# A change to a kernel

A Trainium2 kernel in Tile. Each change is traced through the code before it is run; then its result is given, and at the end why.

## The inputs

From the reference program:

~~~python
D_MODEL = 1024
BATCH = 1
SEQ = 512
DEPTH = 1
HEAD_DIM = 64
NSA_HEADS = D_MODEL // 2 // HEAD_DIM
NSA_KV_GROUPS = 2
CMP_BLOCK = 32
CMP_STRIDE = 16
CMP_HIDDEN = 256
SEL_BLOCK = 64
SEL_TOPN = 16
NSA_WINDOW = 512
SWA_HEADS = D_MODEL // 2 // HEAD_DIM
SWA_KV_HEADS = 2
SWA_WINDOW = 128
REL_BUCKETS = 32
REL_MAX_DIST = 128
MEM_LEN = 256
XATTN_HEADS = 4
XATTN_HEAD_DIM = D_MODEL // XATTN_HEADS
D_FF = ((8 * D_MODEL // 3 + 127) // 128) * 128
NSA_WIDTH = NSA_HEADS * HEAD_DIM
NSA_KV_WIDTH = NSA_KV_GROUPS * HEAD_DIM
SWA_WIDTH = SWA_HEADS * HEAD_DIM
SWA_KV_WIDTH = SWA_KV_HEADS * HEAD_DIM
IN_WIDTH = NSA_WIDTH + 6 * NSA_KV_WIDTH + 3 * NSA_HEADS + SWA_WIDTH + 2 * SWA_KV_WIDTH + 2 * D_MODEL
Q_BLOCK = 128
EPS = 1e-6
NEG_INF = -1e30
FORCE = 1e4
kernel_name = 'hybrid_nsa_swa_sink_macaron_layer'
~~~

The reference program's inputs, by name, type and shape:

~~~text
x: float32 [1, 512, 1024]
mem: float32 [1, 256, 1024]
norm_ffn1: float32 [1, 1024]
w1_gate: float32 [1, 1024, 2816]
w1_up: float32 [1, 1024, 2816]
w1_down: float32 [1, 2816, 1024]
norm_mix: float32 [1, 1024]
w_in: float32 [1, 1024, 4120]
cmp_pe_k: float32 [1, 32, 64]
cmp_w1_k: float32 [1, 2048, 256]
cmp_w2_k: float32 [1, 256, 64]
cmp_pe_v: float32 [1, 32, 64]
cmp_w1_v: float32 [1, 2048, 256]
cmp_w2_v: float32 [1, 256, 64]
attn_sinks: float32 [1, 8]
rel_bias: float32 [32, 16]
w_up_a: float32 [1, 512, 1024]
w_up_b: float32 [1, 512, 1024]
w_out: float32 [1, 1024, 1024]
norm_xattn: float32 [1, 1024]
norm_mem: float32 [1, 1024]
w_xq: float32 [1, 1024, 1024]
w_xkv: float32 [1, 1024, 2048]
w_xo: float32 [1, 1024, 1024]
norm_ffn2: float32 [1, 1024]
w2_gate: float32 [1, 1024, 2816]
w2_up: float32 [1, 1024, 2816]
w2_down: float32 [1, 2816, 1024]
norm_final: float32 [1024]
~~~

## The kernel

This version passes the check below. Parts that the changes do not touch are left out, as marked.

~~~python
import math
from contextlib import ExitStack, contextmanager
import numpy as np
import concourse.bass as bass
import concourse.tile as tile
from concourse import mybir
from concourse._compat import with_exitstack
F32 = mybir.dt.float32
F32R = mybir.dt.float32r
AF = mybir.ActivationFunctionType
ALU = mybir.AluOpType
AX = mybir.AxisListType
PSUM = bass.MemoryType.PSUM
P = 128
D = 1024
S = 512
KT = D // P
NT = S // P
FF = 2816
FT = FF // P
MEM = 256
MT = MEM // P
NCMP = 31
EPS = 1e-6
NEG = -1e30
BIG = 3.0e38
SA = 912
FA = 1040
FB = 384
VC = 408
DOWN = (8, 8, 6)
OFF = (0, 128, 384, 768)
NB = 46
NE = 23
NSTD = {"1": 6, "2": 4}
PREP = {"1": (1, 3), "2": (0, 1)}
NEARLY = 4
AHEAD = 40
LB = 3
PB = 3
STEP = 512
SCALE_V = (128, 512)
QA = 4
QB0 = 14
QB = 2
UP0 = 2
UPD = 2
WA = 27
SLOT_A = "STSffTSfPSTSfPTffPfP"
SLOT_B = "fSSfTTSfffPP"
GRP = ((0,), (1,), (2, 3))
@with_exitstack
def hybrid_layer(ctx: ExitStack, tc: tile.TileContext, a: dict):
    nc = tc.nc
    class Engine:
        pinned = False
        def __init__(self, engine):
            self.engine = engine
        def __getattr__(self, name):
            call = getattr(self.engine, name)
            if not Engine.pinned:
                return call
            return lambda *args, **kw: tc.keep_in_program_order(call(*args, **kw))
    @contextmanager
    def ordered():
        Engine.pinned = True
        yield
        Engine.pinned = False
    V, A, T, SY, G = (Engine(e) for e in (nc.vector, nc.scalar, nc.tensor, nc.sync, nc.gpsimd))
    g = ctx.enter_context(tc.tile_pool(name="g", bufs=1))
    ps = ctx.enter_context(tc.tile_pool(name="ps", bufs=1, space=PSUM))
    def bank(tag):
        n = {"d": 3, "s": 2, "t": 2, "o": 1}[tag]
        return ps.tile([P, 512], F32, tag=tag, name=f"ps_{tag}", bufs=n)
    def f32(ap):
        return ap.bitcast(F32)
    def big(dt, name):
        return g.tile([P, S], dt, tag="B", name=name, bufs=NB)
    def raw_tile():
        return g.tile([P, 1024], F32, tag="wr", name="wr", bufs=3)
    def split(h, l, src):
        A.activation(h, src, AF.Copy)
        V.tensor_sub(l, src, f32(h))
    def wpair():
        return (g.tile([P, 1024], F32R, tag="wh", name="wh", bufs=2),
                g.tile([P, 1024], F32R, tag="wl", name="wl", bufs=2))
    def wload(src, cols=1024, step=STEP):
        raw = raw_tile()
        nc.sync.dma_start(raw[:, :cols], src)
        h, l = wpair()
        with tc.high_priority(offset=AHEAD):
            for c in range(0, cols, step):
                e = min(cols, c + step)
                split(h[:, c:e], l[:, c:e], raw[:, c:e])
        return h, l
    def dense_steps(out, chunks, mh, ml, first=None, step=STEP):
        total = 3 * sum(n for _, n in chunks)
        i = k = 0
        for src, n in chunks:
            h, l = first or wload(src, n * P, step)
            for kk in range(n):
                c = slice(kk * P, (kk + 1) * P)
                for w, m in ((h, mh[k]), (h, ml[k]), (l, mh[k])):
                    yield T.matmul(out, w[:, c], m, start=i == 0, stop=i == total - 1)
                    i += 1
                k += 1
    def dense(*args, **kw):
        for _ in dense_steps(*args, **kw):
            pass
    x = [big(F32, f"x{k}") for k in range(KT)]
    def load_x(k):
        nc.sync.dma_start(x[k], a["x"][k * P:(k + 1) * P, :])
    raw0 = [raw_tile(), raw_tile()]
    src0 = [a["w1_gate"][0], a["w1_up"][0]]
    gains = g.tile([P, 6 * KT], F32, name="gains")
    nc.scalar.dma_start(gains, a["gains"])
    def load_w(i, c0, c1):
        nc.sync.dma_start(raw0[i][:, c0:c1], src0[i][:, c0:c1])
    load_w(0, 0, 256)
    load_x(0)
    load_w(1, 0, 256)
    load_x(1)
    load_w(0, 256, 1024)
    load_x(2)
    load_w(1, 256, 1024)
    for k in range(3, KT):
        load_x(k)
    ident = g.tile([P, P], F32, name="ident")
    nc.gpsimd.dma_start(ident, a["ident"])
    pe = g.tile([P, 64], F32, name="pe")
    sinks = g.tile([P, 8], F32, name="sinks")
    rowm = g.tile([P, 1], F32, name="rowm")
    ones = g.tile([P, 1], F32, name="ones")
    V.memset(ones, 1.0)
    xh = [big(F32R, f"xh{k}") for k in range(KT)]
    xl = [big(F32R, f"xl{k}") for k in range(KT)]
    class Norm:
        def __init__(self, width, tag, nsq=1, tsq=None, tacc=None):
            self.tsq = tsq or ("sq" + tag, nsq)
            self.tacc = tacc or ("acc" + tag, 1)
            self.w = width
            self.n = width // P
            self.tag = tag
            self.acc = None
        def feed(self, pool, src):
            sq = pool.tile([P, self.w], F32, tag=self.tsq[0], name="sq", bufs=self.tsq[1])
            A.activation(sq[:, :self.w], src, AF.Square)
            if self.acc is None:
                self.acc = pool.tile([P, self.w], F32, tag=self.tacc[0], name="acc", bufs=self.tacc[1])
                V.tensor_copy(self.acc[:, :self.w], sq[:, :self.w])
            else:
                V.tensor_add(self.acc[:, :self.w], self.acc[:, :self.w], sq[:, :self.w])
        def sums(self):
            st = bank("t")
            for j in range(self.n):
                T.matmul(st[:, j:j + 1], self.acc[:, j * P:(j + 1) * P], ones, start=True, stop=True)
            return st
        def sums2(self, more, c0):
            st = bank("t")
            n = more.shape[1] // P
            for i, (src, o) in enumerate(((self.acc, c0), (more, 0))):
                for j in range(n):
                    T.matmul(st[:, j:j + 1], src[:, o + j * P:o + (j + 1) * P], ones,
                             start=i + j == 0, stop=i == 1, skip_group_check=True)
            return st
        def rstd(self, st, n):
            v = g.tile([P, NT], F32, tag="nv", name="nv", bufs=2)[:, :n]
            r = g.tile([P, NT], F32, tag="nr" + self.tag, name="nr", bufs=2)[:, :n]
            e = g.tile([P, NT], F32, tag="ne", name="ne", bufs=2)[:, :n]
            V.tensor_scalar(v, st[:, :n], 1.0 / D, EPS, op0=ALU.mult, op1=ALU.add)
            A.activation(e, v, AF.Sqrt)
            V.reciprocal(r, e)
            V.tensor_mul(e, r, v)
            V.scalar_tensor_tensor(e, e, -0.5, r, op0=ALU.mult, op1=ALU.mult)
            V.scalar_tensor_tensor(r, e, 1.5, r, op0=ALU.add, op1=ALU.mult)
            return r
        def finish(self):
            n = self.n
            r = self.rstd(self.sums(), n)
            bc = bank("t")
            for j in range(n):
                T.matmul(bc[:, j * P:(j + 1) * P], r[:, j:j + 1].to_broadcast([P, P]), ident,
                         start=True, stop=True)
            rb = g.tile([P, S], F32, tag="rb" + self.tag, name="rb", bufs=1)[:, :self.w]
            A.activation(rb, bc[:, :self.w], AF.Copy)
            self.r, self.rb = r, rb
            return self
    def gain(i, k):
        return gains[:, i * KT + k:i * KT + k + 1]
    def scale_split(h, l, src, gcol):
        A.activation(h, src, AF.Copy, scale=gcol)
        V.scalar_tensor_tensor(l, src, gcol, f32(h), op0=ALU.mult, op1=ALU.subtract)
    def ffn(pool, tag, nrm_in, gin, nrm, gi, first=None, hook=None, done=None):
        def ext(name, dt=F32):
            return pool.tile([P, S], dt, tag="E", name=name, bufs=NE)
        wsrc = {"g": a[f"w{tag}_gate"], "u": a[f"w{tag}_up"]}
        act, ah, al = [None] * FT, [None] * FT, [None] * FT
        def act_split(f):
            ah[f], al[f] = (big(F32R, n) if f < 15 else ext(n, F32R) for n in ("ah", "al"))
            split(ah[f], al[f], act[f])
        blk = {n: [None, None] for n in ("b11", "b21", "b22", "n1", "t3", "n2", "t4")}
        nstd = NSTD[tag]
        def halves(t):
            return t.rearrange("p (j c) -> p j c", j=2)
        def prepare(i):
            ys = []
            for z, k0 in (("h", 2 * i), ("l", 2 * i + 4)):
                y = pool.tile([P, 1024], F32, tag=("h2", "h4")[i] + z, name="y", bufs=1)
                for j in range(2):
                    V.scalar_tensor_tensor(y[:, j * S:(j + 1) * S], x[k0 + j], gain(gin, k0 + j), nrm_in.rb,
                                           op0=ALU.mult, op1=ALU.mult)
                ys.append(halves(y))
            yt, yb = ys
            ta, tb_, ba, bb = yt[:, :, :256], yt[:, :, 256:], yb[:, :, :256], yb[:, :, 256:]
            sums = {n: big(F32, n + "s") for n in ("n1", "t3", "n2", "t4")}
            v = {n: halves(t) for n, t in sums.items()}
            V.tensor_sub(v["n1"], ta, tb_)
            V.tensor_sub(v["t3"], bb, tb_)
            V.scalar_tensor_tensor(v["n2"], v["n1"], -1.0, bb, op0=ALU.mult, op1=ALU.subtract)
            V.scalar_tensor_tensor(v["t4"], v["n2"], -1.0, ba, op0=ALU.mult, op1=ALU.subtract)
            for n, src in (("b11", ta), ("b21", ba), ("b22", bb)):
                h, l = big(F32R, n), big(F32R, n)
                A.activation(halves(h), src, AF.Copy)
                V.tensor_sub(halves(l), src, halves(f32(h)))
                blk[n][i] = h, l
            for n in ("t3", "t4", "n2", "n1"):
                h, l = ext(n, F32R), ext(n, F32R)
                split(h, l, sums[n])
                blk[n][i] = h, l
        pairs = [(w, f) for f in range(nstd, FT, 2) for w in "gu"]
        NQ = len(pairs)
        q_ = [dict() for _ in range(NQ)]
        def load(q):
            w, f = pairs[q]
            q_[q]["r1"] = raw_tile()
            SY.dma_start(q_[q]["r1"], wsrc[w][f])
        def load1(q):
            w, f = pairs[q]
            d = q_[q]
            w = wsrc[w]
            d["s"] = pool.tile([P, 1024], F32, tag="S", name="s31", bufs=3)
            s31 = halves(d["s"])
            o = w[f + 1]
            SY.dma_start(s31, bass.AP(o.tensor, o.offset, [[1024, P], [0, 2], [1, 512]]))
            o = w[f]
            G.dma_start(s31, bass.AP(o.tensor, o.offset, [[1024, P], [P * 1024 + 512, 2], [1, 512]]),
                        accum_op=ALU.add)
        def load2(q):
            w, f = pairs[q]
            q_[q]["r2"] = pool.tile([P, 1024], F32, tag="R2", name="r2", bufs=1)
            SY.dma_start(q_[q]["r2"][:, 512:], wsrc[w][f + 1][:, 512:])
        for f in range(nstd):
            pg, pu = bank("d"), bank("d")
            fg, fu = first if first and f == 0 else (None, None)
            dense(pg, [(wsrc["g"][f], KT)], xh, xl, fg, step=1024)
            t1 = ext("t1")
            V.tensor_mul(t1, pg, nrm_in.rb)
            s1 = ext("s1")
            A.activation(s1, t1, AF.Silu)
            V.tensor_mul(s1, s1, nrm_in.rb)
            dense(pu, [(wsrc["u"][f], KT)], xh, xl, fu, step=1024)
            act[f] = big(F32, "act")
            V.tensor_mul(act[f], pu, s1)
            if f == nstd - 3:
                with ordered():
                    load1(0)
            if f in PREP[tag]:
                prepare(PREP[tag].index(f))
            if f == nstd - 2:
                with ordered():
                    load1(1)
                    load1(2)
                    load2(0)
        def hl(tag_, n):
            return tuple(pool.tile([P, n], F32R, tag=tag_ + z, name=tag_ + z, bufs=1) for z in "hl")
        def s2(q):
            d = q_[q]
            d["s2"] = ext("s2")
            V.tensor_add(d["s2"], d["s"][:, 512:], d["r1"][:, :512])
        def s4(q):
            d = q_[q]
            V.tensor_add(d["r2"][:, :512], d["s2"], d["r1"][:, 512:])
        def h1(q):
            d = q_[q]
            d["h1"] = wpair()
            split(*d["h1"], d["r1"])
        def h2(q):
            d = q_[q]
            h, l = d["h2"] = hl("h2", 1024)
            split(h[:, :512], l[:, :512], d["s"][:, :512])
            split(h[:, 512:], l[:, 512:], d["s2"])
        def h3(q):
            d = q_[q]
            d["h3"] = hl("h3", 512)
            split(*d["h3"], d["s"][:, 512:])
        def h4(q):
            d = q_[q]
            d["h4"] = hl("h4", 1024)
            split(*d["h4"], d["r2"])
        def product(out, w, c0, n, start=False):
            i = 0
            for k in range(4):
                c = slice(c0 + k * P, c0 + (k + 1) * P)
                bh, bl = (t[:, k % 2 * 256:k % 2 * 256 + 256] for t in blk[n][k // 2])
                for ww, m in ((w[0], bh), (w[0], bl), (w[1], bh)):
                    T.matmul(out, ww[:, c], m, start=start and i == 0, stop=i == 11, skip_group_check=True)
                    i += 1
        def join_b(q):
            d = q_[q]
            d["c2"] = ext("c2")
            V.tensor_add(d["c2"][:, 256:], d["gb"], d["p7"])
        def join_a(q):
            d = q_[q]
            V.tensor_add(d["c2"][:, :256], d["x"], d["p7"])
            w, f = pairs[q]
            if w == "g":
                d["sg1"] = ext("sg")
                A.activation(d["sg1"], d["c2"], AF.Silu, scale=-1.0)
            else:
                act[f + 1] = big(F32, "act")
                V.scalar_tensor_tensor(act[f + 1], d["c2"], -1.0, q_[q - 1]["sg1"],
                                       op0=ALU.mult, op1=ALU.mult)
        def out_g(q, half):
            d = q_[q]
            w, f = pairs[q]
            c = slice(half * 256, half * 256 + 256)
            g = d["gb" if half else "ga"]
            if w == "g":
                if not half:
                    d["sg0"] = ext("sg")
                A.activation(d["sg0"][:, c], g, AF.Silu)
            else:
                if not half:
                    act[f] = big(F32, "act")
                V.tensor_mul(act[f][:, c], g, q_[q - 1]["sg0"][:, c])
        with ordered():
            load(0)
            load(1)
        for n in "sstt":
            t = bank(n)
            T.matmul(t, xh[0][:, :P], xl[0], start=True, stop=True, skip_group_check=True)
        def chunks(m):
            ch, o = [], 0
            for n in DOWN:
                ch.append((a[f"w{tag}_down"][m][:, o * P:(o + n) * P], n))
                o += n
            return ch
        def down_weights(m, c):
            src, n = chunks(m)[c]
            return wload(src, n * P)
        ahead = []
        def seven():
            h1(0)
            s2(0)
            h2(0)
            early = list(range(NEARLY))
            for q in range(NQ + 1):
                d = q_[q] if q < NQ else None
                e = q_[q - 1] if q else None
                if d:
                    x_, ga, gb = (bank(n)[:, :256] for n in "dst")
                    d["x"], d["ga"], d["gb"] = x_, ga, gb
                    product(x_, d["h1"], 0, "b11", True)
                    A.activation(ga, x_, AF.Copy)
                    h3(q)
                    if q + 3 < NQ:
                        load1(q + 3)
                    if q + 2 < NQ:
                        load(q + 2)
                    if q + 1 < NQ:
                        s2(q + 1)
                    p7 = bank("o")[:, :256]
                    product(p7, d["h2"], 0, "t3", True)
                    t = ext("p7")[:, :256]
                    A.activation(t, p7, AF.Copy)
                    d["p7"] = t
                    if q + 1 < NQ:
                        h1(q + 1)
                if e:
                    join_b(q - 1)
                    product(e["x"], e["h4"], 512, "t4")
                    join_a(q - 1)
                if d:
                    s4(q)
                    product(x_, d["h2"], 512, "n2")
                    A.activation(gb, x_, AF.Copy)
                    if q + 1 < NQ:
                        h2(q + 1)
                    product(ga, d["h1"], 512, "b21")
                    out_g(q, 0)
                if e:
                    product(e["gb"], e["h4"], 0, "b22")
                    out_g(q - 1, 1)
                if q + 1 >= NQ:
                    ahead.append(down_weights(q + 1 - NQ, 0))
                if d:
                    h4(q)
                    if q + 1 < NQ:
                        load2(q + 1)
                    if early:
                        act_split(early.pop(0))
                    product(gb, d["h3"], 0, "n1")
        with ordered():
            seven()
        def finish_m(m, pd):
            V.scalar_tensor_tensor(x[m], pd, 0.5, x[m], op0=ALU.mult, op1=ALU.add)
            if done:
                done(m)
            else:
                nrm.feed(pool, x[m])
        if hook:
            hook(0)
        two = [bank("d"), bank("d")]
        o = 0
        for c, n in enumerate(DOWN):
            ws = [ahead[m] if c == 0 else down_weights(m, c) for m in range(2)]
            for f in range(o, o + n):
                if ah[f] is None:
                    act_split(f)
            for m in range(2):
                h, l = ws[m]
                for kk in range(n):
                    cc = slice(kk * P, (kk + 1) * P)
                    f = o + kk
                    for z, (w, v) in enumerate(((h, ah[f]), (h, al[f]), (l, ah[f]))):
                        T.matmul(two[m], w[:, cc], v, start=f == 0 and z == 0, stop=f == FT - 1 and z == 2)
            o += n
        for m in range(2):
            finish_m(m, two[m])
        for m in range(2, KT):
            if hook:
                hook(m)
            pd = bank("d")
            if done and m == KT - 1:
                for c0 in (0, S // 2):
                    c = slice(c0, c0 + S // 2)
                    dense(pd[:, :S // 2], chunks(m), [t[:, c] for t in ah], [t[:, c] for t in al])
                    V.scalar_tensor_tensor(x[m][:, c], pd[:, :S // 2], 0.5, x[m][:, c], op0=ALU.mult, op1=ALU.add)
                    done(m, c0)
                    pd = bank("d") if c0 == 0 else None
                continue
            dense(pd, chunks(m), ah, al, step=1024)
            finish_m(m, pd)
        if not done:
            for m in range(KT):
                xh[m], xl[m] = big(F32R, f"xh{m}"), big(F32R, f"xl{m}")
                scale_split(xh[m], xl[m], x[m], gain(gi, m))
    fa_d = tc.dram_tile([8, FA], F32, name="fa_d")
    fb_d = tc.dram_tile([8, FB], F32, name="fb_d")
    fa_r = [tc.dram_tile([P, FA], F32, name=f"fa_r{h}") for h in range(8)]
    fb_r = [tc.dram_tile([P, FB], F32, name=f"fb_r{h}") for h in range(8)]
    x_d = tc.dram_tile([KT, P, S], F32, name="x_d")
    with tc.tile_pool(name="f1", bufs=1, reuse_waits="tile") as pool:
        first = [wpair(), wpair()]
        def part(i, c0, c1):
            h, l = first[i]
            split(h[:, c0:c1], l[:, c0:c1], raw0[i][:, c0:c1])
        n1 = Norm(S, "x", tsq=("E", NE), tacc=("E", NE))
        with ordered():
            part(0, 0, 256)
            for k in range(KT + 4):
                if k < KT:
                    scale_split(xh[k], xl[k], x[k], gain(0, k))
                    if k < 3:
                        part(*((1, 0, 256), (0, 256, 1024), (1, 256, 1024))[k])
                if k >= 4:
                    n1.feed(pool, x[k - 4])
        n1.finish()
        tb = {}
        TB = ((0, 1024, "h2h", "h4h"), (1024, FA + FB - 1024, "h2l", "h4l"))
        def tables(m):
            if m == 0:
                tb["rel"] = pool.tile([33, 16], F32, name="rel")
                G.dma_start(tb["rel"], a["rel"])
                G.dma_start(pe, a["pe"])
                G.dma_start(rowm, a["rowm"])
                G.dma_start(sinks, a["sinks"].to_broadcast([P, 8]))
                for c0, n, _, _ in TB:
                    tb[c0] = pool.tile([P, 1024], F32, tag="S", name="oh32", bufs=3)
                    G.dma_start(tb[c0][:, :n], a["oh"][:, c0:c0 + n])
# ... lines 481 to 483 left out
            rr = pool.tile([P, 16], F32R, name="rr")
            with ordered():
                V.memset(rr.bitcast(F32), 0.0)
                split(rr[:33], rr[64:97], rel)
            for c0, n, t_oh, t_f in TB:
                oh32 = tb[c0]
                oh = pool.tile([P, 1024], F32R, tag=t_oh, name="oh", bufs=1)
                A.activation(oh[:, :n], oh32[:, :n], AF.Copy)
                fab = pool.tile([P, 1024], F32, tag=t_f, name="fab", bufs=1)
                for lo, hi, hs, dst in ((0, FA, slice(0, 8), fa_d), (FA, FA + FB, slice(8, 16), fb_d)):
                    for e0 in range(max(c0, lo), min(c0 + n, hi), 512):
                        e1 = min(e0 + 512, c0 + n, hi)
                        c = slice(e0 - c0, e1 - c0)
                        b = bank("t")
                        T.matmul(b[:8, :e1 - e0], rr[:, hs], oh[:, c], start=True, stop=True)
                        V.tensor_copy(fab[:8, c], b[:8, :e1 - e0])
                        nc.gpsimd.dma_start(dst[:, e0 - lo:e1 - lo], fab[:8, c])
            for r, d, n in ((fa_r, fa_d, FA), (fb_r, fb_d, FB)):
                for j in range(4):
                    for h in (j, 4 + j):
                        nc.gpsimd.dma_start(r[h], d[h:h + 1].to_broadcast([P, n]))
        n2 = Norm(S, "x", tsq=("E", NE), tacc=("E", NE))
        ffn(pool, "1", n1, 0, n2, 1, first, tables)
        for k in range(KT):
            nc.gpsimd.dma_start(x_d[k], x[k])
        n2.finish()
    rb, rs = n2.rb, n2.r
    n3 = Norm(S, "x", tsq=("q32", 1), tacc=("osw", 1))
    with tc.tile_pool(name="mix", bufs=1, reuse_waits="tile") as mp:
        def tmp(tag, n=1, dt=F32):
            return mp.tile([P, S], dt, tag=tag, name=tag, bufs=n)
        def small(name, w=4, n=3):
            return mp.tile([P, w], F32, tag="sm" + name, name=name, bufs=n)
        def ltile():
            return mp.tile([P, 1280], F32, tag="L", name="L", bufs=LB)
        def win(i):
            return [(a["w_in"][i], KT)]
        nsink = mp.tile([P, 8], F32, name="nsink")
        V.tensor_scalar(nsink, sinks, -1.0, None, op0=ALU.mult)
        hr = mp.tile([P, NT], F32, name="hr")
        V.tensor_scalar(hr, rs, 0.5, None, op0=ALU.mult)
        cst = ltile()
        w2k, w2v, zero = cst[:, 64:320], cst[:, 320:448], cst[:, 448:576]
        nc.sync.dma_start(w2k, a["w2k"])
        nc.sync.dma_start(w2v, a["w2v"])
        V.memset(zero, 0.0)
        vcs = [[mp.tile([P, P], F32R, name=f"vcs{gg}{i}") for i in range(2)] for gg in range(2)]
        fh = [big(F32R, "fh").rearrange("p (j c) -> p j c", c=P) for _ in range(4)]
        fl = [big(F32R, "fl").rearrange("p (j c) -> p j c", c=P) for _ in range(4)]
        def compress_in(kind):
            pj = bank("d")
            dense(pj, win(kind), xh, xl)
            c32 = tmp("q32")
            V.tensor_mul(c32, pj, rb)
            cv = c32.rearrange("p (n s) -> p n s", s=16)
            for b in range(2):
                f = big(F32, "F").rearrange("p (j g n) -> p j g n", g=2, n=32)
                V.memset(f[:, :, :, NCMP:], 0.0)
                for par in range(2):
                    for gg in range(2):
                        src = cv[gg * 64:(gg + 1) * 64, b:b + NCMP, par::2].rearrange("p n j -> p j n")
                        pv = pe[gg * 64:(gg + 1) * 64, kind * 32 + (par != gg) * 16 + b * 8:][:, :8]
                        V.tensor_add(f[par * 64:(par + 1) * 64, :, gg, :NCMP], src,
                                     pv.unsqueeze(2).to_broadcast([64, 8, NCMP]))
                f = f.rearrange("p j g n -> p j (g n)")
                for c in range(2):
                    o = slice(kind * 64, kind * 64 + 64)
                    split(fh[2 * b + c][:, :, o], fl[2 * b + c][:, :, o], f[:, 4 * c:4 * c + 4, :])
        def compress_mlp(between):
            ph = bank("s")
            for c in range(8):
                h, l = wload(a["cw1"][c])
                for jl in range(2):
                    jp = 2 * c + jl
                    mh, ml = fh[jp // 4][:, jp % 4, :], fl[jp // 4][:, jp % 4, :]
                    wc = slice(jl * 512, jl * 512 + 512)
                    for z, (w, m) in enumerate(((h, mh), (h, ml), (l, mh))):
                        T.matmul(ph, m, w[:, wc], start=jp == 0 and z == 0, stop=jp == 15 and z == 2)
                if c in between:
                    between[c]()
# ... lines 564 to 596 left out
        def wide(n):
            return mp.tile([P, 544], F32R, tag="kks", name=n, bufs=4)
# ... lines 599 to 632 left out
        gsig = mp.tile([P, 24, NT], F32, name="gsig")
        vst = [mp.tile([P, 6, 2, 64], F32R, name=f"vst{i}") for i in range(NT)]
# ... lines 635 to 640 left out
        V.tensor_scalar(gsig, gsig, 0.5, 0.5, op0=ALU.mult, op1=ALU.add)
# ... lines 642 to 656 left out
        def spread(pt, n):
            h = tmp("pth", PB, F32R)
            l = tmp("ptl", PB, F32R)
            A.activation(h[:, :n], pt[:, :n], AF.Copy)
            V.tensor_sub(l[:, :n], pt[:, :n], f32(h[:, :n]))
            return h, l
        def gather(po, o32, gg):
            own = slice(gg * 64, gg * 64 + 64)
            oth = slice(64 - gg * 64, 128 - gg * 64)
            t = tmp("osw")
            A.activation(t[own], po[oth], AF.Copy)
            V.tensor_add(o32[own], po[own], t[own])
        def pvmm(po, cols, w, h, l, src, start=False):
            T.matmul(po[:, cols], w, h[:, src], start=start, stop=False, skip_group_check=True)
            T.matmul(po[:, cols], w, l[:, src], start=False, stop=False, skip_group_check=True)
        def score(out, q, i, kk, ks):
            tk = slice(i * P, (i + 1) * P)
            first = T.matmul(out, q[:, tk], kk[0][:, ks], start=True, stop=False)
            T.matmul(out, q[:, tk], kk[1][:, ks], start=False, stop=True)
            return first
        def scale_rows(sl, r):
            if sl.shape[1] in SCALE_V:
                V.tensor_scalar(sl, sl, r, None, op0=ALU.mult)
            else:
                A.activation(sl, sl, AF.Copy, scale=r)
        def head_a(h, q):
            gg = h // 4
            hd = {}
            def start(br):
                if br:
                    hd["strip"] = mp.tile([P, SA], F32, tag="strA", name="strA", bufs=2)
                    fap = fa_r[h][0, 127:127 + SA]
                    nc.gpsimd.dma_start(hd["strip"], bass.AP(fap.tensor, fap.offset, [[FA - 1, P], [1, SA]]))
                else:
                    hd["lc"] = mp.tile([P, NT, 32], F32, tag="lc", name="lc", bufs=2)
                hd[br] = ltile(), small("ms"), small("ss")
            def cadd(i, src):
                c = 31 + (3 - i) * P
                V.tensor_add(hd["lc"][:, i, :], src, hd["strip"][:, c:c + 497:16])
# ... lines 696 to 715 left out
            def norm(br):
                L, ms, ss = hd[br]
                r = small("r")
                V.reciprocal(r, ss)
                V.tensor_mul(r, r, gsig[:, (br + 1) * 8 + h, :])
                for i in (0, 1, 2, 3):
                    scale_rows(L[:, OFF[i]:OFF[i] + (i + 1) * P], r[:, i:i + 1])
            def cmp_norm():
# ... lines 724 to 735 left out
                c2 = hd["c2"] = mp.tile([P, 256], F32R, tag="c2", name="c2", bufs=1)
                cz = c2.rearrange("p (a z i) -> p a z i", a=2, z=2)
                split(cz[:, :, 0, :], cz[:, :, 1, :], lc.rearrange("p (a i) n -> p a (i n)", a=2))
            def turn(br, g):
# ... lines 740 to 749 left out
                L = hd[br][0]
# ... lines 751 to 771 left out
            def unit(br):
                ss = [lambda: (start(br), rows(br, 3))] + [lambda i=i: rows(br, i) for i in (2, 1, 0)]
                ss.append(lambda: (norm(br), None if br else cmp_norm()))
                n = 3 if br else 4
                return (ss, [lambda g=g: turn(br, g) for g in range(n)],
                        [lambda g=g: values(br, g) for g in range(n)],
                        None if br else lambda o32: gather(hd["po"], o32, gg))
            return [unit(1), unit(0)]
        def head_b(h, q):
            gg = h // 4
            hd = {}
            def part(i):
                return hd["L"][:, i * 256 + (P if i == 0 else 0):(i + 1) * 256]
            def start():
                hd["strip"] = mp.tile([P, 256], F32, tag="strB", name="strB", bufs=2)
                fap = fb_r[h][0, 127:127 + 256]
                nc.gpsimd.dma_start(hd["strip"], bass.AP(fap.tensor, fap.offset, [[FB - 1, P], [1, 256]]))
                hd["L"], hd["ms"], hd["ss"] = ltile(), small("ms"), small("ss")
            def rows(pr):
                sp = bank("s")
                two = []
                for i in (2 * pr, 2 * pr + 1):
                    c = (i % 2) * 256
                    lo = P if i == 0 else 0
                    o = sp[:, c + lo:c + 256]
                    score(o, q, i, kkb[gg], slice(max(i - 1, 0) * P, (i + 1) * P))
                    two.append((i, lo, o))
                for i, lo, o in two:
                    V.tensor_tensor_reduce(part(i), o, hd["strip"][:, lo:], -1.0, BIG, ALU.add, ALU.min,
                                           hd["ms"][:, i:i + 1])
# ... lines 802 to 815 left out
            def turn(g):
                if g == 0:
                    hd["po"] = bank("o")
                pt = bank("t")
                c = 0
                for s in grps[g]:
                    for i in range(s, min(s + 2, NT)):
                        o = i * 256 + (P if i == s else 0)
                        T.transpose(pt[:, c:c + P], hd["L"][:, o:o + P], ident)
                        c += P
                hd["pt", g] = spread(pt, c)
            def values(g):
                ph, pl = hd["pt", g]
                c = 0
                for s in grps[g]:
                    n = min(256, S - s * P)
                    pvmm(hd["po"], slice(s * P, s * P + n), vst[s][:, 4 + gg].rearrange("p z d -> p (z d)"),
                         ph, pl, slice(c, c + n), start=s == 0)
                    c += n
# ... lines 835 to 837 left out
        gt = {}
        def gate(ab, m):
            pj = bank("d")
            yield from dense_steps(pj, win((13, 21)[ab] + m), xh, xl)
            t = big(F32, "gate")
            V.tensor_mul(t, pj, rb)
            A.activation(t, t, AF.Tanh, scale=0.5)
            gt[ab, m] = t
        def up(which, m0, oh, ol, then):
            h, l = wload(a[which][m0 // 2])
            for mm in range(2):
                pj = bank("d")
                n = 0
                for k in range(4):
                    c = slice((mm * 4 + k) * P, (mm * 4 + k + 1) * P)
                    for w, m in ((h, oh[k]), (h, ol[k]), (l, oh[k])):
                        yield T.matmul(pj, w[:, c], m, start=n == 0, stop=n == 11)
                        n += 1
                then(m0 + mm, pj)
        def up_a(m, pj):
            V.scalar_tensor_tensor(gt[0, m], gt[0, m], 1.0, pj, op0=ALU.add, op1=ALU.mult)
        oah, oal, obh, obl = [], [], [], []
        def run(steps):
            for _ in steps:
                pass
# ... lines 863 to 869 left out
        def pull(n):
            end = made["n"] + n
            while made["n"] < end and rest:
                mm = next(rest[0], None)
                if mm is None:
                    rest.pop(0)
                    continue
                made["n"] += 1
                made["last"] = mm
# ... lines 879 to 885 left out
        def unit(u):
            j, z, h, k = units[u]
            if (j, z) not in heads:
                while 5 + j not in qs:
                    pull(1)
                heads[j, z] = (head_a if j < 4 else head_b)(h, qs[5 + j][z])
            return heads[j, z][k]
# ... lines 893 to 928 left out
        mh, ml = [None] * KT, [None] * KT
        def up_b(m, pj):
            t = tmp("zg", 2)
            V.scalar_tensor_tensor(t, gt[1, m], 1.0, pj, op0=ALU.add, op1=ALU.mult)
            V.tensor_add(t, t, gt[0, m])
            mh[m], ml[m] = big(F32R, "mh"), big(F32R, "ml")
            split(mh[m], ml[m], t)
# ... lines 936 to 963 left out
    with tc.tile_pool(name="xa", bufs=1, reuse_waits="tile") as xp:
        def halves(n):
            out = []
            for k in range(0, KT, 2):
                t = big(F32R, n)
                out += [t[:, :MEM], t[:, MEM:]]
            return out
        def tmp(tag, n=1, dt=F32):
            return xp.tile([P, S], dt, tag=tag, name=tag, bufs=n)
# ... lines 973 to 999 left out
        def xq(hd):
            out = []
            for dt in range(2):
                pj = bank("d")
                dense(pj, [(a["w_xq"][2 * hd + dt], KT)], xh, xl)
                q32 = tmp("tmp", 3)
                V.scalar_tensor_tensor(q32, pj, 1.0 / 16, n3.rb, op0=ALU.mult, op1=ALU.mult)
                h = tmp("xqh", 4, F32R)
                l = tmp("xql", 4, F32R)
                split(h, l, q32)
                out.append((h, l))
            return out
        def xscores(hd, q):
            L = xp.tile([P, NT, MEM], F32, tag="xL", name="xL", bufs=2)
            ss = xp.tile([P, NT], F32, tag="xs", name="xs", bufs=2)
            mx = xp.tile([P, NT], F32, tag="xm", name="xm", bufs=2)
# ... lines 1016 to 1026 left out
            r = xp.tile([P, NT], F32, tag="xr", name="xr", bufs=2)
# ... lines 1028 to 1031 left out
        def xvalues(hd, L):
            pts = []
            for t in range(MT):
# ... lines 1035 to 1039 left out
                split(h, l, pt)
                pts.append((h, l))
            for dt in range(2):
                po = bank("o")
                n = 0
                c = slice((hd % 2) * 256 + dt * P, (hd % 2) * 256 + (dt + 1) * P)
                for t in range(MT):
                    for w, m in ((vh, pts[t][0]), (vh, pts[t][1]), (vl, pts[t][0])):
                        T.matmul(po, w[t][hd // 2][:, c], m, start=n == 0, stop=n == 5)
                        n += 1
                split(oh[2 * hd + dt], ol[2 * hd + dt], po)
        qn = xq(0)
        for hd in range(4):
# ... lines 1053 to 1057 left out
        for m in range(KT):
            pj = bank("d")
            dense(pj, [(a["w_xo"][m], KT)], oh, ol)
            V.tensor_add(x[m], pj, x[m])
            scale_split(xh[m], xl[m], x[m], gain(3, m))
            n4.feed(xp, x[m])
        n4.finish()
    n5 = Norm(S, "x", tsq=("E", NE), tacc=("E", NE))
    with tc.tile_pool(name="f2", bufs=1, reuse_waits="tile") as pool:
        gx = []
        halves = [[], []]
        def turn(half, i, ks):
            if len(halves[half]) <= i:
                halves[half].append(bank(("ssot", "ddds")[half][i]))
            for k in ks:
                c = (k - 4 * half) * P
                T.transpose(halves[half][i][:, c:c + P], gx[k][:, i * P:(i + 1) * P], ident)
        def finish(c0):
            c = slice(c0, c0 + S // 2)
            tiles = range(c0 // P, c0 // P + 2)
            m = KT - 1
            sq = pool.tile([P, S], F32, tag="E", name="sq", bufs=NE)[:, :S // 2]
            A.activation(sq, x[m][:, c], AF.Square)
            V.tensor_scalar(gx[m][:, c], x[m][:, c], gain(4, m), None, op0=ALU.mult)
            for i in tiles:
                turn(1, i, range(4, m))
            st = n5.sums2(sq, c0)
            for i in tiles:
                turn(1, i, (m,))
            r = n5.rstd(st, 2)
            for i in tiles:
                o = pool.tile([P, D], F32, tag="S", name="out", bufs=3)
                rr = r[:, i % 2:i % 2 + 1]
                A.activation(o[:, :512], halves[0][i], AF.Copy, scale=rr)
                V.tensor_scalar(o[:, 512:], halves[1][i], rr, None, op0=ALU.mult)
                if c0:
                    nc.scalar.dma_start(a["out"][i * P:(i + 1) * P, :512], o[:, :512])
                    nc.sync.dma_start(a["out"][i * P:(i + 1) * P, 512:], o[:, 512:])
                else:
                    (nc.sync if i % 2 else nc.scalar).dma_start(a["out"][i * P:(i + 1) * P, :], o)
        def done(m, c0=0):
            if c0 == 0:
                gx.append(big(F32, "gx"))
            if m == KT - 1:
                finish(c0)
                return
            A.activation(gx[m], x[m], AF.Copy, scale=gain(4, m))
            n5.feed(pool, x[m])
            if m == 3:
                for i in range(NT):
                    turn(0, i, range(4))
        ffn(pool, "2", n4, 3, n5, None, done=done)
OUT = (S, D)
def _tiles(w):
    kk, n = w.shape
    return np.ascontiguousarray(
        w.reshape(kk // P, P, n // P, P).transpose(2, 1, 0, 3).reshape(n // P, P, kk))
def _buckets():
    d = np.arange(S)
    dm = np.maximum(d, 1).astype(np.float32)
    large = 16 + (np.log(dm / np.float32(16)) / np.float32(math.log(128 / 16)) * np.float32(16)).astype(np.int32)
    large = np.minimum(large, 31)
    return np.where(d < 16, d, large)
def _onehot(width, top, limit):
    bk = _buckets()
    oh = np.zeros((33, width), np.float32)
    for c in range(width):
        d = top - c
        oh[bk[d] if 0 <= d < limit else 32, c] = 1.0
    return oh
def _layout(inp):
    f = {k: np.asarray(v) for k, v in inp.items()}
    out = {}
    out["x"] = f["x"][0].T
    out["mem"] = f["mem"][0].T
    gl = [f["norm_ffn1"][0], f["norm_mix"][0], f["norm_xattn"][0], f["norm_ffn2"][0], f["norm_final"], f["norm_mem"][0]]
    out["gains"] = np.concatenate([v.reshape(KT, P).T for v in gl], axis=1)
    for t in "12":
        out[f"w{t}_gate"] = _tiles(f[f"w{t}_gate"][0])
        out[f"w{t}_up"] = _tiles(f[f"w{t}_up"][0])
        out[f"w{t}_down"] = _tiles(f[f"w{t}_down"][0])
    w = f["w_in"][0]
    def pair(c0):
        return np.concatenate(
            [w[:, c0 + hd * 64:c0 + hd * 64 + 64] for j in range(4) for hd in (j, 4 + j)], axis=1)
    cols = [w[:, 512:640], w[:, 640:768], w[:, 768:896], w[:, 1024:1152], w[:, 1816:1944],
            pair(0), pair(1304), w[:, 2072:3096], w[:, 3096:4120]]
    out["w_in"] = _tiles(np.concatenate(cols, axis=1))
    vc = np.concatenate([w[:, 896:1024], w[:, 1152:1280], w[:, 1944:2072], w[:, 1280:1304]], axis=1)
    out["vcat"] = vc.reshape(KT, P, VC).transpose(1, 0, 2).reshape(P, KT * VC)
    pes = []
    for n in "kv":
        p = f[f"cmp_pe_{n}"][0].reshape(16, 2, 64)
        pes.append(p.transpose(1, 2, 0).reshape(P, 16))
        pes.append(p[:, ::-1].transpose(1, 2, 0).reshape(P, 16))
    out["pe"] = np.concatenate(pes, axis=1)
    w1 = np.concatenate([f[f"cmp_w1_{n}"][0].reshape(8, 2, P, 256) for n in "kv"], axis=3)
    out["cw1"] = w1.transpose(0, 2, 1, 3).reshape(8, P, 1024)
    k2 = f["cmp_w2_k"][0].reshape(2, P, 64)
    out["w2k"] = np.concatenate([k2, k2], axis=2).transpose(1, 0, 2).reshape(P, 256)
    out["w2v"] = f["cmp_w2_v"][0].reshape(2, P, 64).transpose(1, 0, 2).reshape(P, 128)
    out["sinks"] = f["attn_sinks"].reshape(1, 8)
    out["rel"] = np.concatenate([f["rel_bias"], np.full((1, 16), NEG, np.float32)], axis=0)
    for n, s in (("wua", "w_up_a"), ("wub", "w_up_b")):
        r = f[s][0].reshape(2, 4, 64, D).transpose(1, 0, 2, 3).reshape(S, D)
        t = _tiles(r)
        out[n] = t.reshape(4, 2, P, S).transpose(0, 2, 1, 3).reshape(4, P, 2 * S)
    out["w_out"] = _tiles(f["w_out"][0])
    out["w_xq"] = _tiles(f["w_xq"][0])
    out["w_xo"] = _tiles(f["w_xo"][0])
    kv = f["w_xkv"][0]
    out["w_xk"] = _tiles(kv[:, :D])
    out["w_xv"] = kv[:, D:].reshape(4, 2, P, 2, 512).transpose(3, 0, 2, 1, 4).reshape(2, 4, P, 1024)
    out["ident"] = np.eye(P, dtype=np.float32)
    oh = np.concatenate([_onehot(FA, 511, S), _onehot(FB, 255, 128)], axis=1)
    gap = np.zeros((31, FA + FB), np.float32)
    out["oh"] = np.concatenate([oh, gap, oh, gap], axis=0)
    out["rowm"] = (np.arange(P) >= 31).astype(np.float32).reshape(P, 1)
    return {k: np.ascontiguousarray(v) for k, v in out.items()}
def kernel(**inputs):
    import concourse.bacc as _bacc
# ... lines 1179 to 1182 left out
    for name, v in _layout(inputs).items():
        arrays[f"in_{name}_dram"] = v
        aps[name] = nc.dram_tensor(f"in_{name}_dram", v.shape, F32, kind="ExternalInput").ap()
    aps["out"] = nc.dram_tensor("out_0_dram", OUT, F32, kind="ExternalOutput").ap()
    with _tile.TileContext(nc) as tc:
        hybrid_layer(tc, aps)
    r = _run(nc, [arrays], core_ids=[0])
    return r.results[0]["out_0_dram"].reshape(1, S, D)
~~~

## The check

Each version is built for the chip and then run in the instruction-level simulator with its race detector on. The run must end, and the outputs must be finite and agree with the reference within bounds. A version can fail by a data race, a semaphore race, a deadlock, NaN or inf, wrong values, a read of memory that it has not written, or a refusal by the build. The simulator fills memory that was never written with NaN and refuses most reads of bytes that still belong to an earlier tile. Tile gives a tile its slot at its first write; tiles of one tag take their slots in the order in which the code first writes them, while other ready work may be reordered; a deadlock over slots is found when the kernel is built.

## Change 1, to the kernel above

~~~diff
--- before.py
+++ after.py
@@ -33,8 +33,9 @@
 NB = 46
 NE = 23
 NSTD = {"1": 6, "2": 4}
-PREP = {"1": (1, 3), "2": (0, 1)}
+PREP = {"1": (2, 4), "2": (0, 1)}
 NEARLY = 4
+WARM = 9
 AHEAD = 40
 LB = 3
 PB = 3
@@ -93,11 +94,11 @@
                 e = min(cols, c + step)
                 split(h[:, c:e], l[:, c:e], raw[:, c:e])
         return h, l
-    def dense_steps(out, chunks, mh, ml, first=None, step=STEP):
+    def dense_steps(out, chunks, mh, ml, step=STEP):
         total = 3 * sum(n for _, n in chunks)
         i = k = 0
         for src, n in chunks:
-            h, l = first or wload(src, n * P, step)
+            h, l = wload(src, n * P, step)
             for kk in range(n):
                 c = slice(kk * P, (kk + 1) * P)
                 for w, m in ((h, mh[k]), (h, ml[k]), (l, mh[k])):
@@ -110,21 +111,21 @@
     x = [big(F32, f"x{k}") for k in range(KT)]
     def load_x(k):
         nc.sync.dma_start(x[k], a["x"][k * P:(k + 1) * P, :])
-    raw0 = [raw_tile(), raw_tile()]
-    src0 = [a["w1_gate"][0], a["w1_up"][0]]
+    raw0 = []
     gains = g.tile([P, 6 * KT], F32, name="gains")
     nc.scalar.dma_start(gains, a["gains"])
-    def load_w(i, c0, c1):
-        nc.sync.dma_start(raw0[i][:, c0:c1], src0[i][:, c0:c1])
-    load_w(0, 0, 256)
+    def load_w(i, c0=0, c1=1024):
+        if c0 == 0:
+            raw0.append(raw_tile())
+        nc.sync.dma_start(raw0[i][:, c0:c1], a["w1_first"][i][:, c0:c1])
+    load_w(0, 0, 512)
     load_x(0)
-    load_w(1, 0, 256)
+    load_w(0, 512, 1024)
     load_x(1)
-    load_w(0, 256, 1024)
-    load_x(2)
-    load_w(1, 256, 1024)
-    for k in range(3, KT):
-        load_x(k)
+    for i in range(1, 4):
+        load_w(i)
+        load_x(2 * i)
+        load_x(2 * i + 1)
     ident = g.tile([P, P], F32, name="ident")
     nc.gpsimd.dma_start(ident, a["ident"])
     pe = g.tile([P, 64], F32, name="pe")
@@ -199,6 +200,7 @@
             ah[f], al[f] = (big(F32R, n) if f < 15 else ext(n, F32R) for n in ("ah", "al"))
             split(ah[f], al[f], act[f])
         blk = {n: [None, None] for n in ("b11", "b21", "b22", "n1", "t3", "n2", "t4")}
+        late = {}
         nstd = NSTD[tag]
         def halves(t):
             return t.rearrange("p (j c) -> p j c", j=2)
@@ -218,15 +220,20 @@
             V.tensor_sub(v["t3"], bb, tb_)
             V.scalar_tensor_tensor(v["n2"], v["n1"], -1.0, bb, op0=ALU.mult, op1=ALU.subtract)
             V.scalar_tensor_tensor(v["t4"], v["n2"], -1.0, ba, op0=ALU.mult, op1=ALU.subtract)
-            for n, src in (("b11", ta), ("b21", ba), ("b22", bb)):
-                h, l = big(F32R, n), big(F32R, n)
-                A.activation(halves(h), src, AF.Copy)
-                V.tensor_sub(halves(l), src, halves(f32(h)))
+            raw = {"b11": ta, "b21": ba, "b22": bb}
+            def block(n):
+                if n in raw:
+                    h, l = big(F32R, n), big(F32R, n)
+                    split(halves(h), halves(l), raw[n])
+                else:
+                    h, l = ext(n, F32R), ext(n, F32R)
+                    split(h, l, sums[n])
                 blk[n][i] = h, l
-            for n in ("t3", "t4", "n2", "n1"):
-                h, l = ext(n, F32R), ext(n, F32R)
-                split(h, l, sums[n])
-                blk[n][i] = h, l
+            for n in blk:
+                if i == 0 or n in ("b11", "t3"):
+                    block(n)
+                else:
+                    late[n] = block
         pairs = [(w, f) for f in range(nstd, FT, 2) for w in "gu"]
         NQ = len(pairs)
         q_ = [dict() for _ in range(NQ)]
@@ -250,15 +257,18 @@
             q_[q]["r2"] = pool.tile([P, 1024], F32, tag="R2", name="r2", bufs=1)
             SY.dma_start(q_[q]["r2"][:, 512:], wsrc[w][f + 1][:, 512:])
         for f in range(nstd):
-            pg, pu = bank("d"), bank("d")
-            fg, fu = first if first and f == 0 else (None, None)
-            dense(pg, [(wsrc["g"][f], KT)], xh, xl, fg, step=1024)
+            if first and f < 2:
+                pg, pu = first[2 * f:2 * f + 2]
+            else:
+                pg, pu = bank("d"), bank("d")
+                dense(pg, [(wsrc["g"][f], KT)], xh, xl, step=1024)
             t1 = ext("t1")
             V.tensor_mul(t1, pg, nrm_in.rb)
             s1 = ext("s1")
             A.activation(s1, t1, AF.Silu)
             V.tensor_mul(s1, s1, nrm_in.rb)
-            dense(pu, [(wsrc["u"][f], KT)], xh, xl, fu, step=1024)
+            if not (first and f < 2):
+                dense(pu, [(wsrc["u"][f], KT)], xh, xl, step=1024)
             act[f] = big(F32, "act")
             V.tensor_mul(act[f], pu, s1)
             if f == nstd - 3:
@@ -298,6 +308,8 @@
             d["h4"] = hl("h4", 1024)
             split(*d["h4"], d["r2"])
         def product(out, w, c0, n, start=False):
+            if n in late:
+                late.pop(n)(n)
             i = 0
             for k in range(4):
                 c = slice(c0 + k * P, c0 + (k + 1) * P)
@@ -350,7 +362,10 @@
             return wload(src, n * P)
         ahead = []
         def seven():
-            h1(0)
+            d = q_[0]
+            h, l = d["h1"] = wpair()
+            for c in (slice(0, 512), slice(512, 1024)):
+                split(h[:, c], l[:, c], d["r1"][:, c])
             s2(0)
             h2(0)
             early = list(range(NEARLY))
@@ -451,18 +466,30 @@
     fb_r = [tc.dram_tile([P, FB], F32, name=f"fb_r{h}") for h in range(8)]
     x_d = tc.dram_tile([KT, P, S], F32, name="x_d")
     with tc.tile_pool(name="f1", bufs=1, reuse_waits="tile") as pool:
-        first = [wpair(), wpair()]
-        def part(i, c0, c1):
-            h, l = first[i]
-            split(h[:, c0:c1], l[:, c0:c1], raw0[i][:, c0:c1])
         n1 = Norm(S, "x", tsq=("E", NE), tacc=("E", NE))
+        warm = pool.tile([P, 1], F32R, name="warm")
         with ordered():
-            part(0, 0, 256)
+            V.memset(f32(warm), 0.0)
+            for _ in range(WARM):
+                T.matmul(bank("t"), warm.to_broadcast([P, P]), warm.to_broadcast([P, S]), start=True, stop=True)
+            first = [bank(n) for n in "ddss"]
             for k in range(KT + 4):
                 if k < KT:
-                    scale_split(xh[k], xl[k], x[k], gain(0, k))
-                    if k < 3:
-                        part(*((1, 0, 256), (0, 256, 1024), (1, 256, 1024))[k])
+                    if k % 2 == 0:
+                        h, l = wpair()
+                    cols = ((0, 512), (512, 1024))[k % 2] if k < 2 else (0, 1024)
+                    if k < 2 or k % 2 == 0:
+                        c = slice(*cols)
+                        A.activation(h[:, c], raw0[k // 2][:, c], AF.Copy)
+                    A.activation(xh[k], x[k], AF.Copy, scale=gain(0, k))
+                    if k < 2 or k % 2 == 0:
+                        V.tensor_sub(l[:, c], raw0[k // 2][:, c], f32(h[:, c]))
+                    V.scalar_tensor_tensor(xl[k], x[k], gain(0, k), f32(xh[k]), op0=ALU.mult, op1=ALU.subtract)
+                    for z, (w, m) in enumerate(((h, xh), (l, xh), (h, xl))):
+                        for t in range(4):
+                            o = k % 2 * 512 + t * P
+                            T.matmul(first[t], w[:, o:o + P], m[k], start=k == 0 and z == 0,
+                                     stop=k == KT - 1 and z == 2)
                 if k >= 4:
                     n1.feed(pool, x[k - 4])
         n1.finish()
@@ -1136,6 +1163,8 @@
         out[f"w{t}_gate"] = _tiles(f[f"w{t}_gate"][0])
         out[f"w{t}_up"] = _tiles(f[f"w{t}_up"][0])
         out[f"w{t}_down"] = _tiles(f[f"w{t}_down"][0])
+    w1 = np.stack([out[f"w1_{n}"][t].reshape(P, KT, P) for t in range(2) for n in ("gate", "up")], axis=2)
+    out["w1_first"] = w1.reshape(P, 4, 1024).transpose(1, 0, 2)
     w = f["w_in"][0]
     def pair(c0):
         return np.concatenate(
~~~

### Trace

1. The hunks in order.
 - Constants: `PREP["1"]` becomes (2, 4) and `WARM = 9` is new.
 - `dense_steps` loses its `first` argument.
 - The first loads: `raw0` becomes four tiles of tag `wr` (3 slots), read from `a["w1_first"]`, between the `x` loads.
 - `ffn`: a dict `late` is added.
 - `prepare`: the operand splits move into `block(n)`. For `i == 1` only `b11` and `t3` are made at once; the rest wait in `late`.
 - Standard loop: for `first` and `f < 2` the banks come from `first`, with no `dense`.
 - `product`: pops `late` before its matmuls.
 - `seven`: `h1(0)` is split into halves.
 - `f1` prologue: a `warm` tile, nine matmuls into tag `t`, four banks `ddss`, and interleaved splits and matmuls.
 - `_layout`: adds `w1_first`.

2. `w1_first`. Each `_tiles` entry is [128, 1024], reshaped to [P, KT, P]. Stacking four on axis 2 gives [P, 8, 4, 128], and the reshape to [P, 4, 1024] puts k = 2i in columns 0:512 and k = 2i+1 in 512:1024 of chunk i. The order is gate 0, up 0, gate 1, up 1. The kernel reads `o = k % 2 * 512 + t * P` from chunk `k // 2`, so t = 0..3 are those four weights, and `first[2 * f:2 * f + 2]` gives gate and up of tile f. `kernel` turns every `_layout` key into an input, so the name exists.

3. Prologue columns. At k = 0, `c` is 0:512, and the matmuls read columns 0:512 of `h` and `l`. At k = 1, `c` is 512:1024 in the same pair. At k = 2 a new pair is fully split, and k = 3 reads its upper half without a new split. At k = 7 the stop flag falls on z = 2, `(h, xl)`, the last matmul of each bank. The three products hh, lh, hl are the ones `dense_steps` formed. Each of the four groups has its own bank, so the zero-region rule in the Trainium skill's PSUM page is not strained.

4. Prologue slots. `wh` and `wl` have two slots. The pair at k = 4 waits for the matmuls of k = 0 and 1, which come earlier in the pinned TensorE order. The fourth `wr` tile waits for the reads of `raw0[0]` at k = 0 and 1. Those need `x0` and `x1`, both loaded before it, so that wait can be met. The nine warm matmuls rotate over two `t` banks with no reader, and each bank is free once its matmul is done. `warm` is written by `V.memset` through its fp32 view before any matmul reads it. `n1.finish` later takes `t` banks, which are free by then.

5. Standard loop banks. `first` holds two of three `d` banks and both `s` banks. f = 0 reads the `d` pair through `V.tensor_mul` and f = 1 reads the `s` pair. f = 2 takes `d` banks, already read at f = 0. The later dummy loop over `"sstt"` follows those reads. No cycle here.

6. `prepare(1)` and where its sources live. The y tiles are `tag=("h2", "h4")[i] + z` with `bufs=1`. For i = 1, `yt` has tag `h4h` and `yb` has tag `h4l`. In `block`, `raw = {"b11": ta, "b21": ba, "b22": bb}`, and `ba` and `bb` are slices of `yb`. So a late `b21` or `b22` keeps a reader of the `h4l` tile outstanding. The other late ones, n1, n2 and t4, read `sums`, separate `big` tiles of tag `B`.

7. Who else takes `h4l`? `h4(q)` does `d["h4"] = hl("h4", 1024)`, giving tags `h4h` and `h4l` with `bufs=1`, and `split` writes them: ScalarE writes `h`, VectorE writes `l`. The question is whether every late reader of `yb` comes before `h4(0)`.

8. Run `seven` at q = 0. `d` is set and `e` is None. The products in order are `b11`, `t3`, `n2` (pops n2), `b21` (pops b21, reads `ba`); the `if e:` blocks are skipped. `h4(0)` follows, then product `n1` (pops n1). So `b21` is before `h4(0)`, which closes that half. `b22` is not: its only call is `product(e["gb"], e["h4"], 0, "b22")`, under `if e:`.

9. Run q = 1. `e = q_[0]`. Product `t4` pops t4, and later product `b22` pops `b22` and runs `split(halves(h), halves(l), raw["b22"])`, which reads `bb` in `yb`. This is after `h4(0)` in code order. The accesses to `yb` therefore end only here, while `h4(0)`'s `l` is a new tile of a one-slot tag whose occupant is `yb`.

10. Can the scheduler move the b22 split ahead of `h4(0)`? `seven()` runs under `ordered()`, so `Engine.pinned` is True and each `A` and `V` call goes through `tc.keep_in_program_order`. In `h4(0)` the VectorE `V.tensor_sub(l, src, f32(h))` is the first write of the new `h4l` tile. It needs the slot, and the slot is released after all accessors of `yb`. One of those is the `V.tensor_sub` of the b22 block, which is pinned behind it on VectorE. Each waits for the other.

11. Could the old slot be released earlier, making this a stale read rather than a wait? The release of a tile depends on all of its accessors, and the b22 reads are accessors of `yb`. The new tile cannot get the slot before them, so no read of foreign bytes happens; the schedule stops. For comparison, the previous text made `b22` inside `prepare`, before `seven`, so `yb` was finished by then.

12. Remaining places. The i = 0 splits are all immediate, so tags `h2h` and `h2l` are free before `h2(0)`. `h4h` (`yt`) has `ta` read by `b11` at once, `tb_` only in the sums, so it closes. FFN 2 has the same `late` path and the same cycle, reached later. The halved `h1(0)` writes the same columns as before.

13. Weighing: the layout, the prologue and the banks hold. The late `b22` is a certain fault on every schedule: `h4(0)` waits for the `h4l` slot of `yb`, and the last reader of `yb` is pinned behind `h4(0)`. The forecast is a deadlock over slots, found when the kernel is built.

Verdict before the run: it deadlocks (chance of passing: 4 in 100).

### Result

The version deadlocked.

~~~text
DeadlockException: Deadlock detected!
Tile r2_818 (needed by I-819, InstDMACopy from kernel.py::64) is waiting for a slot of tag 'R2' of pool 'f1' (bufs=1); all of that tag's slots are held by r2_629.
Tile h4l_815 (needed by I-817, InstTensorTensor from kernel.py::64) is waiting for a slot of tag 'h4l' (without tag= or offset=, a tile's tag is its name) of pool 'f1' (bufs=1); all of that tag's slots are held by y_604.
If the tiles on a line above must be live at the same time, raise bufs= for their tag or give some of them another tag.
  line 1216, in kernel: with _tile.TileContext(nc) as tc:
~~~

## Trying a fix

Step 9 found it: `h4l_815` is the low half from `h4(0)`, and `y_604` is `yb`, held for the late `b22`. `r2_818` is the dependent wait of `load2(1)`. The repair builds `b22` before `h4(0)`, keeping it deferred past `prepare`, in both FFNs.

~~~diff
--- before.py
+++ after.py
@@ -410,4 +410,6 @@
                     ahead.append(down_weights(q + 1 - NQ, 0))
                 if d:
+                    if "b22" in late:
+                        late.pop("b22")("b22")
                     h4(q)
                     if q + 1 < NQ:
~~~

At q = 0 the pinned `b22` split now precedes `h4(0)`, so `yb` can be released, and then `r2`. Its two `B` tiles come once the standard loop and dummy matmuls have finished with `xh` and `xl`, so 46 slots suffice. The later peak stays 8 + 22 + 12 + 4 = 46. The other late blocks read separate sums, or precede `h4(0)`. A fault hidden in the prologue is the remaining risk. Chance of passing: 88 in 100.

The patched version passed the check.

The pass confirms that the patch cures the fault for the check; the patched version was not run on a chip. It gives up part of the deferral of `b22`, from q = 1 to q = 0. No run tested the second FFN alone. "The later peak stays 8 + 22 + 12 + 4 = 46" is false for `seven`: `act[20]` is first written after the last `b11` and `b21` products, so those terms are not live together.

## Why change 1 failed

The deciding rule is Tile's: a slot is released after all accessors of its tile and granted to the next tile at that tile's first write. Under `ordered()` an accessor pinned behind that write on the same engine can never run. Before the change, `prepare` made `b22` at once, ahead of `seven()`, so every read of `yb` preceded `h4(0)`.

On a chip. The build stops while the instructions are being ordered, so no program exists and nothing reaches a chip.

The trace in hindsight. The forecast before the run was right, and by the true cause; steps 6 to 10 decide it and hold.

Step 12's "FFN 2 has the same `late` path and the same cycle" follows from the code, but the build stops in pool `f1`, so the failing run does not show the second FFN's cycle; the patched version makes `b22` before `h4(q)` in `seven`, which both FFNs use.

Step 4 is false in one detail, "Those need `x0` and `x1`": in the pinned order the reads of `raw0[0]` at k = 1 stand behind the uses of `x[0]` but ahead of the uses of `x[1]`, so they need only `x0`; its conclusion that the wait can be met holds. Step 5 is also wrong in a detail, "f = 2 takes `d` banks, already read at f = 0": tag `d` has three banks and `first` holds two, so the third was not read at f = 0 and f = 2 can take it without that wait; the conclusion that there is no cycle holds. The `R2` line of the message was not foreseen in the trace; it is a consequence of the same wait. The pass of the patched version shows that the `w1_first` layout, the warm matmuls and the four prologue banks (steps 2 to 5) meet the check.

To carry over. When work that reads a tile is deferred into a pinned sequence, find its first actual trip, guards such as `if e:` included, and check that it precedes the first write that must take that tile's slot. With `bufs=1` that is the next first write of the same tag; with more slots it can be a later one.
